# A change to a kernel

A Trainium2 kernel in raw Bass. Each change is traced through the code before it is run; then its result is given, and at the end why.

## The inputs

From the reference program:

~~~python
D_MODEL = 2048
BATCH = 1
SEQ = 256
DEPTH = 1
CHUNK = 64
MIX_WIDTH = D_MODEL
POOL_WIDTH = MIX_WIDTH // 2
POOL_WINDOWS = (2, 4, 8, 16)
POOL_GROUP = POOL_WIDTH // len(POOL_WINDOWS)
HGRN_WIDTH = MIX_WIDTH - POOL_WIDTH
HGRN_HEAD_DIM = 128
HGRN_HEADS = HGRN_WIDTH // HGRN_HEAD_DIM
IN_WIDTH = POOL_WIDTH + 4 * HGRN_WIDTH
D_FF = 4 * D_MODEL
EPS = 1e-6
GRID_W = 64
CTX_LEN = 256
N_MIXERS = 3
N_MOD = 6
NEG_INF = -1e30
D_FF_2 = 5632
FFN_CONV = 3
CHUNK_2 = 128
A_WIDTH = 2 * D_MODEL
A_GROUPS = 16
NA_HEADS = 16
NA_HEAD_DIM = D_MODEL // NA_HEADS
NA_KH_MAX = 8
NA_KW = 16
RNN_WIDTH = D_MODEL
RNN_HEADS = 16
RNN_HEAD_DIM = RNN_WIDTH // RNN_HEADS
RNN_CONV = 4
RG_C = 8.0
N_A_LAYERS = (DEPTH + N_MIXERS - 1) // N_MIXERS
N_B_LAYERS = (DEPTH + N_MIXERS - 2) // N_MIXERS
N_C_LAYERS = (DEPTH + N_MIXERS - 3) // N_MIXERS
_drawn_inputs = setup_inputs
def setup_inputs(seed=0):
    out = dict(first_inputs(seed))
    for name, value in second_inputs(seed + 1).items():
        if name != "x":
            out[name + "_2"] = value
    return out
def setup_inputs(seed=0):
    import zlib
    import numpy as np
    out = dict(_drawn_inputs(seed))
    spreads = {}
    factors = {'pool_b': 4.947,
     'ada_b_2': 2.673,
     'ffn_conv_b_2': 7.666,
     'a_g_v_2': 3.61,
     'a_b_s_2': 2.764}
    for name, (base, spread) in spreads.items():
        noise = np.random.default_rng([zlib.crc32(name.encode()), seed]).standard_normal(out[name].shape)
        drawn = base * np.exp(spread * noise) if base else spread * noise
        out[name] = jnp.asarray(drawn.astype(out[name].dtype))
    for name, factor in factors.items():
        out[name] = (out[name] * factor).astype(out[name].dtype)
    return out
~~~

## The kernel

This version passes the check below. Parts that the changes do not touch are left out, as marked.

~~~python
import concourse.bass as bass
from concourse import mybir
from contextlib import ExitStack
F32 = mybir.dt.float32
F32R = mybir.dt.float32r
I32 = mybir.dt.int32
ACT = mybir.ActivationFunctionType
ALU = mybir.AluOpType
AX = mybir.AxisListType
P = 128
T = 256
D = 2048
KT = D // P
NC = 512
MT = NC // P
UK = 2
UW = UK * NC
RING = 4
# ... lines 19 to 34 left out
G_MLP = 14
G_AV = G_MLP + 32
G_AU = G_AV + 8
G_FF = G_AU + 16
# ... lines 39 to 45 left out
ADA_PER_VEC = 32
H_A, H_F = 16, 24
S_X, S_MIX, S_X1, S_MLP, S_X2, S_ATT, S_END = range(7)
# ... lines 49 to 64 left out
def build(nc, xt, wstream, astream, adab, gains, rows, gvrow, cwp, bsp, wsT, poolw, poolp, lbl, masks, corr,
          eye_in, out):
    ctx = ExitStack()
    with ctx:
        ctx.enter_context(nc.sbuf_tensor("slab", [P, SPAN // 4], F32))
# ... lines 70 to 76 left out
        def place(name, offset, shape, dt=F32):
            return nc.alloc_sbuf_tensor_at(name, shape, dt, offset=offset)
        sem = lambda n: ctx.enter_context(nc.semaphore(n))
        KB = 1024
# ... lines 81 to 83 left out
        xs = place("xs", region(32 * KB), [P, KT, 2 * T], F32R)
        o_hs = region(32 * KB)
        hs = place("hs", o_hs, [P, KT, 2 * T], F32R)
# ... lines 87 to 90 left out
        o_vs = region(4 * KB)
        o_t = region(10 * KB)
        xn = place("xn", o_t, [P, 3, 2, T])
        rsw = place("rsw", o_t, [P, 2, P])
# ... lines 95 to 100 stand in the diff
        acc = place("acc", o_out, [P, 2, D])
        ws = place("ws", o_out, [P, 16, P])
        gate2 = place("gate2", o_out + 8 * KB, [P, D])
        vtok = place("vtok", o_v, [P, 2, AV])
# ... lines 105 to 107 left out
        zt = place("zt", o_v + 16 * KB, [P, MT, T])
        gt = place("gt", o_v + 20 * KB, [P, MT, T])
        zs = place("zs", o_v + 24 * KB, [P, 2, MT, T])
# ... lines 111 to 145 left out
        ones = place("ones", region(512), [P, P])
# ... lines 147 to 154 left out
        rs = place("rs", region(64), [P, 7, 2])
# ... lines 156 to 163 left out
        bank = [ctx.enter_context(nc.psum_tensor(f"bank{i}", [P, NC], F32)) for i in range(4)]
        mis = [ctx.enter_context(nc.psum_tensor(f"mis{i}", [P, NC], F32)) for i in range(4)]
# ... lines 166 to 180 left out
        unit_used = sem("unit_used")
        bank_free = sem("bank_free")
        tok_ready = sem("tok_ready")
        tr_done = sem("tr_done")
        hid_hi = sem("hid_hi")
        hid_lo = sem("hid_lo")
# ... lines 187 to 197 left out
        y_ready = sem("y_ready")
# ... lines 199 to 201 left out
        ss_ready = sem("ss_ready")
        var_ready = sem("var_ready")
        sd_ready = sem("sd_ready")
        rs_ready = sem("rs_ready")
# ... lines 206 to 211 stand in the diff
        xs_hi = sem("xs_hi")
        xs_lo = sem("xs_lo")
        tile_t = sem("tile_t")
        tile_hi = sem("tile_hi")
# ... lines 216 to 256 left out
        def span_at(l):
            return 4 * T - 2 * (4 * T // LEVELS[l])
        def halves(ap, m):
            return ap.rearrange("p (n s m) -> p n s m", s=2, m=m)
# ... lines 261 to 267 stand in the diff
            if j == G_DT:
                return first_unit(j) + 10
            return G_OUT * GU + 12 if j == G_OUT else first_unit(j) + units_of(j)
        block = ctx.enter_context(nc.Block())
        @block.sync
        def _(sp):
# ... lines 274 to 283 left out
            def row(r, dst):
                sp.dma_start(dst[:, :], rows[r:r + 1, :].to_broadcast([P, D])).then_inc(row_arrived[r], 16)
            def spatial_part(g):
                sp.dma_start(ws[:, 2 * g:2 * g + 2, :], wsT[:, 2 * g:2 * g + 2, :]).then_inc(ws_arrived, 16)
            def gv_part(g):
                sp.dma_start(gvb[:, :], gvrow[0:1, g * NC:(g + 1) * NC].to_broadcast([P, NC])).then_inc(gv_arrived, 16)
# ... lines 290 to 347 left out
        def _(pe):
# ... lines 349 to 392 left out
            def token_half(src, kt0, n, last, o, b):
                slot = n % RING
                h = slice(b * P, (b + 1) * P)
                l = slice(T + b * P, T + (b + 1) * P)
                for k in range(UK):
                    c = slice(k * NC, (k + 1) * NC)
# ... lines 399 to 406 left out
            def group(j, src, token=True, wait=None, between=None, by_halves=False, second=None):
                n, units = first_unit(j), units_of(j)
                if j >= 2:
                    pe.wait_ge(bank_free, 2 * j if j == G_FF else 2 * j - 2)
                for u in range(units):
                    if wait:
                        pe.wait_ge(*wait(u))
                    if by_halves and u == units - 1:
                        last_unit(src, UK * u, n + u, [sum_bank(j, b)[:, :] for b in range(2)])
# ... lines 416 to 422 stand in the diff
                    if between:
                        between(u)
            def to_features(z, i):
# ... lines 426 to 431 left out
                elif i >= 4:
                    pe.wait_ge(tm_ready, 7 * (z - 2) + i - 4) if i > 4 else pe.wait_ge(tile_t, 2 * (z - 2) + 2)
                for k in range(2):
                    for b in range(2):
                        o = mis[i % 4][:, k * T + b * P:k * T + (b + 1) * P]
# ... lines 437 to 442 left out
            def normed(z):
                def wait(u):
                    if z < 2:
                        return xs_lo, 8 * z + u + 1
                    return (xs_lo, 16 + 7 * (z - 2) + u) if u else (tile_lo, 2 * (z - 2) + 1)
                return wait
            def entering(z):
                def between(u):
                    if u + 3 < 8:
                        to_features(z, u + 3)
                return between
# ... lines 454 to 461 stand in the diff
                                          t1[:, b, m * P:(m + 1) * P], eye[:, :])
                    if m % 2:
                        mm.then_inc(tr_done, 1)
            def level(hf, it):
                m, b = LEVELS[it - 1], mis[it % 2]
# ... lines 467 to 473 left out
                else:
                    pe.wait_ge(h_both, hf * (len(LEVELS) - 1) + it)
                    for h in range(4):
                        k = slice(h * P, (h + 1) * P)
# ... lines 478 to 480 left out
            def diagonal(hf):
# ... lines 482 to 484 left out
                for s in range(8):
                    h, tt = s // 2, s % 2
                    mm = pe.matmul(mis[2 + tt][:, h * P:(h + 1) * P], kk[:, h * T + tt * P:h * T + (tt + 1) * P],
                                   qq[:, 4 * hf + h, tt * P:(tt + 1) * P], start=True, stop=True)
                mm.then_inc(h_sc, 1)
            def turn():
                pe.wait_ge(h_evac, 2 * ITEMS)
                pe.wait_ge(bank_free, 12)
# ... lines 493 to 495 left out
            def weigh():
                pe.wait_ge(h_turned, 2)
                for hh in range(HEADS):
                    hf, h = hh // 4, hh % 4
                    c = slice(h * P, (h + 1) * P)
                    v = [vv[:, s, hh * P:(hh + 1) * P] for s in range(2)]
                    pe.matmul(mis[hf][:, c], sc[:, hf, 0, h, :], v[0], start=True, stop=True)
                    pe.matmul(mis[2 + hf][:, c], sc[:, hf, 2, h, :], v[0], start=True, stop=False)
                    mm = pe.matmul(mis[2 + hf][:, c], sc[:, hf, 1, h, :], v[1], start=False, stop=True)
                mm.then_inc(h_o, 1)
            def pool():
# ... lines 507 to 509 left out
                for e in range(POOLT):
                    for k in range(2):
                        mm = pe.matmul(mis[e // 2][:, (e % 2) * T:(e % 2 + 1) * T],
# ... lines 513 to 515 left out
            def heads_to_features(hf):
                pe.wait_ge(h_y, hf + 1)
                pe.wait_ge(mix_t, 4)
                for hh in range(4 * hf, 4 * hf + 4):
                    for b in range(2):
                        mm = pe.transpose(mis[hh // 2][:, (hh % 2) * T + b * P:(hh % 2) * T + (b + 1) * P],
                                          oo[:, b, hh * P:(hh + 1) * P], eye[:, :])
                    if hh % 2:
                        mm.then_inc(h_tr, 1)
# ... lines 525 to 532 stand in the diff
            pe.wait_ge(cst, 1)
            busy(12, ones)
            pe.wait_ge(first_arrived, 32)
            enter(0)
            work = {}
            for hf, j0 in ((0, 2), (1, 4)):
                for it in range(ITEMS):
                    work[(j0 + (it + ITEM_AT) // GU, (it + ITEM_AT) % GU)] = (hf, it)
            for j in range(G_OUT):
                def between(u, j=j):
# ... lines 543 to 549 stand in the diff
                    if (j, u) == (6, 1):
                        turn()
                    if (j, u) == (6, 3):
                        weigh()
                    if (j, u) == (8, 5):
                        pool()
                    if (j, u) == (9, 6):
                        heads_to_features(0)
                group(j, xs, token=j in (4, 5, 8, 9), wait=normed(0), between=between)
            for i in range(2 * GU):
                g, u = i // (GU // 2) % 2, i % (GU // 2) + i // GU * (GU // 2)
                if u == 0:
                    pe.wait_ge(bank_free, 2 * (G_OUT + g) - 2)
                pe.wait_ge(mix_lo, u + 1)
                token_unit(hs, UK * u, G_OUT * GU + i, u == 0, u == GU - 1, bank[2 * g:2 * g + 2])
                if i == 5:
                    heads_to_features(1)
            for g in (2, 3):
                group(G_OUT + g, hs, by_halves=g == 3)
            pe.wait_ge(mix_lo, 8)
            busy(14, eye)
# ... lines 571 to 592 stand in the diff
                def between(u, g=g):
                    if g == 0:
                        entering(2)(u)
                group(G_AV + g, xs, wait=normed(2), between=between, second=None if g else (tile_lo, 2))
# ... lines 597 to 603 stand in the diff
                                       start=True, stop=True)
                mm.then_inc(mixs_ready, 1)
            for half in range(2):
                for p in range(4):
                    g = 4 * half + p
# ... lines 609 to 615 stand in the diff
                            spatial(g)
                    group(G_AU + 8 * half + p, xs, wait=normed(2), between=between)
                for g in range(4):
# ... lines 619 to 625 stand in the diff
            enter(3)
            for c in range(3):
                ups = 8 if c < 2 else 6
                for p in range(ups):
                    group(G_FF + 12 * c + p, xs, token=False, wait=normed(3),
                          between=entering(3) if c == 0 and p == 0 else None,
                          second=None if c or p else (tile_lo, 4))
                if c < 2:
                    for g in range(4):
                        group(G_FF + 12 * c + ups + g, hs, wait=lambda u: (hid_lo, 2 * (H_F + 4 * c) + u + 1))
            hid = lambda u: (hid_lo, 2 * (H_F + 8) + u + 1)
            for i in range(2 * DTU):
                g, u = (i // 4 % 2, i % 4) if i < 8 else ((i - 8) // 2, 4 + i % 2)
                j = G_DT + g
                if u == 0:
                    pe.wait_ge(bank_free, 2 * j - 2)
                pe.wait_ge(*hid(u))
                token_unit(hs, UK * u, first_unit(G_DT) + i, u == 0, u == DTU - 1, [sum_bank(j, b) for b in range(2)])
            group(G_DT + 2, hs, wait=hid)
            j = G_DT + 3
            pe.wait_ge(bank_free, 2 * j - 2)
            for u in range(2):
                token_unit(hs, UK * u, first_unit(j) + u, u == 0, False, [sum_bank(j, b) for b in range(2)])
            for u in range(2, DTU):
                pe.wait_ge(lo_ready, first_unit(j) + u + 1)
                mm = token_half(hs, UK * u, first_unit(j) + u, u == DTU - 1, sum_bank(j, 0)[:, :], 0)
            mm.then_inc(half_ready, 1)
            for u in range(2, DTU):
                token_half(hs, UK * u, first_unit(j) + u, u == DTU - 1, sum_bank(j, 1)[:, :], 1).then_inc(unit_used, 1)
        @block.scalar
        def _(act):
# ... lines 657 to 664 left out
            def square_sum(dst, src, total):
# ... lines 666 to 668 left out
                act.activation(dst, src, ACT.Square, accum_out=total).then_inc(sq_step, 1)
            def split(n):
# ... lines 671 to 676 left out
                act.activation(whi[:, slot, :], raw[:, slot, :], ACT.Copy).then_inc(hi_ready, 1)
            def body(j, evac, after=None, done=0, last=True):
                units = units_of(j)
                for i in range(units):
                    if i == units - 1 and evac:
                        evac()
                    if i >= done and (last or i < units - 1):
                        split(first_unit(j) + RING + i)
                    if after:
                        after(i)
            def sqrt_table():
                act.activation(cell(), one[:, :], ACT.Sqrt)
            def sums_read(s):
                act.activation(cell(), one[:, :], ACT.Copy).then_inc(ss_ready, 1)
            def root(s):
                act.wait_ge(var_ready, s + 1)
                act.activation(sd[:, s, :], var[:, s, :], ACT.Sqrt, bias=eps[:, :], scale=1.0 / D
                               ).then_inc(sd_ready, 1)
            def feature_tmp(z, i):
# ... lines 696 to 700 left out
                for k in range(2):
                    t = 2 * i + k
                    ins = act.activation(t1[:, i % 2, k * T:(k + 1) * T], mis[i % 4][:, k * T:(k + 1) * T], ACT.Identity,
                                         scale=geff[:, t:t + 1], bias=mod[:, 2 * (z - 2), t:t + 1])
                ins.then_inc(tm_ready, 1)
            def scaled_features(z, j, after):
                for i in range(8):
                    act.wait_ge(xt_done, 8 * z + i + 1)
                    for k in range(2):
                        t = 2 * i + k
                        ins = act.activation(xs[:, t, 0:T], mis[i % 4][:, k * T:(k + 1) * T], ACT.Copy,
                                             scale=gain[:, z, t:t + 1])
                    ins.then_inc(xs_hi, 1)
                    after(i)
                    if 2 <= i < 2 + RING:
                        split(first_unit(j) + RING + i - 2)
            def features(z, j, first=None):
                act.wait_ge(xt_done, 8 * z + 1)
                for k in range(2):
                    o = t1[:, 0, k * T:(k + 1) * T]
                    act.activation(o, mis[0][:, k * T:(k + 1) * T], ACT.Identity, scale=geff[:, k:k + 1],
                                   bias=mod[:, 2 * (z - 2), k:k + 1]).then_inc(tile_t, 1)
                    act.wait_ge(tile_t, 2 * (z - 2) + k + 1)
                    act.activation(xs[:, k, 0:T], o, ACT.Copy).then_inc(tile_hi, 1)
                for i in range(8):
                    if 0 < i < 7:
                        feature_tmp(z, i + 1)
                    if i:
                        act.wait_ge(tm_ready, 7 * (z - 2) + i)
                        act.activation(xs[:, 2 * i:2 * i + 2, 0:T], tiles(t1[:, i % 2, :]), ACT.Copy).then_inc(xs_hi, 1)
                    if i == 0:
                        feature_tmp(z, 1)
                    if first:
                        first(i)
                    if 2 <= i < 2 + RING:
# ... lines 736 to 742 stand in the diff
                act.wait_ge(bank_free, 4 * hf + 4)
                if hf:
                    act.wait_ge(h_ff, 1)
                act.activation(sgf[:, :], fg[:, 4 * hf:4 * hf + 4, :], ACT.Sigmoid).then_inc(h_sg, 1)
            def both(hf, it):
# ... lines 748 to 753 left out
                for a in range(2):
                    ins = act.activation(o[:, :, :, a, :], k[:, :, a, :, a, :], ACT.Copy)
# ... lines 756 to 759 left out
            def head_squares(hf):
                act.wait_ge(h_og, hf + 1)
                c = slice(hf * NC, (hf + 1) * NC)
                act.activation(sq8[:, :, c], oo[:, :, c], ACT.Square).then_inc(h_sq, 1)
                sqrt_table()
            def head_roots(hf):
                act.wait_ge(h_ss, hf + 1)
                h4 = slice(4 * hf, 4 * hf + 4)
                act.activation(hv[:, :, h4], hv[:, :, h4], ACT.Sqrt, bias=eps[:, :], scale=1.0 / HD).then_inc(h_sd, 1)
# ... lines 769 to 773 left out
            def mix_heads(i):
                act.wait_ge(h_tr, i + 1)
                for k in range(2):
                    hh = 2 * i + k
                    ins = act.activation(hs[:, 8 + hh, 0:T], mis[i][:, k * T:(k + 1) * T], ACT.Copy,
                                         scale=pp[:, 2, hh:hh + 1])
# ... lines 780 to 801 left out
            for j in range(G_OUT):
                def after(i, j=j):
                    if (j, i) == (0, 4):
                        root(S_X)
                    if (j, i) == (1, 0):
                        act.wait_ge(rsb_made, 1)
                        act.activation(rsb[:, :], mis[3][:, 0:T], ACT.Copy).then_inc(rsb_ready, 1)
# ... lines 809 to 815 left out
                    if (j, i) == (6, 1):
                        act.wait_ge(h_turn, 1)
                        for c in range(2):
                            act.activation(vv[:, 1, c * NC:(c + 1) * NC], mis[c][:, :], ACT.Copy).then_inc(h_turned, 1)
# ... lines 820 to 840 left out
                def evac(j=j):
# ... lines 842 to 846 left out
                    act.wait_ge(rs_ready, S_X + 1)
                    act.wait_ge(bank_free, 2 * j)
                    act.wait_ge(unit_used, evac_at(j))
                    for b in range(2):
                        act.activation(dst[:, b, :], bank[2 * (j % 2) + b][:, :], kind, scale=rs[:, S_X, b:b + 1]
                                       ).then_inc(bank_free, 1)
                body(j, evac if j in (4, 5, 8, 9) else None, after=after, done=RING if j == 0 else 0)
            def mix_squares(g):
# ... lines 855 to 857 left out
                for b in range(2):
                    if g == 3 and b == 0:
                        act.wait_ge(half_ready, 1)
                    elif g == 3:
                        act.wait_ge(unit_used, evac_at(j))
                    square_sum(t0[:, b, :], bank[2 * (j % 2) + b][:, :], ssq[:, S_MIX, b, g:g + 1])
                if g == 3:
                    sums_read(S_MIX)
            for g in range(4):
                def after(i, g=g):
# ... lines 868 to 877 left out
                body(G_OUT + g, (lambda g=g: mix_squares(g)) if g else None, after=after, last=g < 3)
            root(S_MIX)
            split(first_unit(G_MLP) + RING - 1)
            scaled_features(1, G_MLP, lambda i: None)
# ... lines 882 to 898 stand in the diff
                    square_sum(wide[:, 0:NC], acc[:, b, g * NC:(g + 1) * NC], ssq[:, S_MLP, b, g:g + 1])
                if g == 3:
                    sums_read(S_MLP)
            for q in range(4):
# ... lines 903 to 922 stand in the diff
                         last=not (q == 3 and g == 3))
            root(S_MLP)
            for c in range(4):
# ... lines 926 to 929 left out
            root(S_X2)
            split(first_unit(G_AV) + RING - 1)
            features(2, G_AV)
            def gelu_v(j, g):
                act.wait_ge(unit_used, evac_at(j))
                for b in range(2):
                    dst = vtok[:, b, g * NC:(g + 1) * NC]
                    act.activation(dst, bank[2 * (j % 2) + b][:, :], ACT.Gelu_apprx_tanh).then_inc(bank_free, 1)
                    act.wait_ge(bank_free, 2 * j + b + 1)
                    square_sum(t0[:, b, :], dst, ssv[:, b, g:g + 1])
            for g in range(8):
                body(G_AV + g, lambda: gelu_v(G_AV + g, g), done=RING if g == 0 else 0)
            act.activation(cell(), one[:, :], ACT.Copy).then_inc(ssv_ready, 1)
            act.wait_ge(var_v, 1)
            act.activation(rv[:, :], rv[:, :], ACT.Sqrt, bias=eps[:, :], scale=1.0 / AV).then_inc(sd_v, 1)
# ... lines 945 to 951 stand in the diff
            def gated_squares(s, g, before):
                for b in range(2):
                    act.wait_ge(gx_ready, before + 2 * g + b + 1)
# ... lines 955 to 957 left out
            for half in range(2):
                for p in range(4):
                    g = 4 * half + p
                    body(G_AU + 8 * half + p, lambda: gelu_u(G_AU + 8 * half + p, g),
                         after=lambda i: hidden_hi(H_A + g - 1, 4 * (p - 1), 2) if i == 3 and p else None)
                for g in range(4):
                    def after(i, g=g):
                        if i == 3 and g == 0:
                            hidden_hi(H_A + 4 * half + 3, 12, 2)
                        if half and g == 3 and i == 5:
                            sqrt_table()
                    body(G_AU + 8 * half + 4 + g, (lambda g=g: gated_squares(S_ATT, g, 0)) if half else None,
                         after=after, last=not (half and g == 3))
            root(S_ATT)
            split(first_unit(G_FF) + RING - 1)
            features(3, G_FF)
            def low_parts(j):
                act.wait_ge(unit_used, evac_at(j))
                for m in range(MT):
                    act.activation(zs[:, j % 2, m, :], (bank, mis)[j % 2][m][:, T:], ACT.Copy).then_inc(zl_ready, 1)
            def centre(j, pair, off):
                if off == 0:
                    act.wait_ge(hid_lo, 2 * (H_F + pair))
                for b in range(2):
                    act.wait_ge(bank_free, 2 * j + b + 1)
# ... lines 983 to 997 left out
            def value(i, j, pair, tile):
                if i == 0:
                    centre(j, pair, FF2T)
                if i in (2, 3):
                    b = i - 2
                    act.wait_ge(prod_ready, pair * 2 + b + 1)
                    act.activation(hs[:, tile + 2 * b:tile + 2 * b + 2, 0:T], tiles(t1[:, b, :]), ACT.Copy
                                   ).then_inc(hid_hi, 1)
            for c in range(3):
                ups = 8 if c < 2 else 6
                for p in range(ups // 2):
                    j, pair = G_FF + 12 * c + 2 * p, 4 * c + p
                    body(j, None, after=lambda i: value(i, j - 1, pair - 1, 4 * (p - 1)) if p else None,
                         done=RING if j == G_FF else 0)
# ... lines 1012 to 1014 left out
                for g in range(4):
                    def after(i, g=g):
# ... lines 1017 to 1023 left out
            for b in range(2):
# ... lines 1025 to 1030 left out
                act.wait_ge(rs_ready, S_END + 1 + b)
# ... lines 1032 to 1034 left out
        def _(dve):
# ... lines 1036 to 1047 left out
            def ada(k):
                v, t, half = k // ADA_PER_VEC, k % ADA_PER_VEC // 2, k % 2
# ... lines 1050 to 1054 left out
            def body(j, evac, after=None, done=0, last=True, before=None):
                units = units_of(j)
                for i in range(units):
                    if before:
                        before(i)
                    if i == units - 1 and evac:
                        evac()
                    if i >= done and (last or i < units - 1):
                        split(first_unit(j) + RING + i)
                    if (k := ada_tile(j, i)) is not None:
                        ada(k)
                    if after:
                        after(i)
            def ada_take(v, behind):
# ... lines 1069 to 1071 left out
                dve.tensor_tensor(mod[:, v, :], asum[:, :], ab[:, v, :], ALU.add).then_inc(mod_ready, 1)
            def variance(s, w):
                dve.wait_ge(ss_ready, s + 1)
                dve.tensor_reduce(var[:, s, :], ssq[:, s, :, 0:w], AX.X, ALU.add).then_inc(var_ready, 1)
            def inverse(s):
                dve.wait_ge(sd_ready, s + 1)
                dve.reciprocal(rs[:, s, :], sd[:, s, :]).then_inc(rs_ready, 1)
                dve.wait_ge(rs_ready, s + 1)
# ... lines 1080 to 1092 left out
            def first_lo(z):
                for k in range(2):
                    dve.wait_ge(tile_hi, 2 * (z - 2) + k + 1)
                    dve.tensor_tensor(xs[:, k, T:2 * T], t1[:, 0, k * T:(k + 1) * T], xs[:, k, 0:T].bitcast(F32),
                                      ALU.subtract).then_inc(tile_lo, 1)
            def features_lo(z, i):
                dve.wait_ge(xs_hi, 16 + 7 * (z - 2) + i)
                dve.tensor_tensor(xs[:, 2 * i:2 * i + 2, T:2 * T], tiles(t1[:, i % 2, :]),
                                  xs[:, 2 * i:2 * i + 2, 0:T].bitcast(F32), ALU.subtract).then_inc(xs_lo, 1)
# ... lines 1102 to 1122 left out
            def hidden_lo(hg, tile, pair):
                for m in range(2):
                    dve.wait_ge(hid_hi, 2 * hg + m + 1)
                    c = slice(tile + 2 * m, tile + 2 * m + 2)
                    dve.tensor_tensor(hs[:, c, T:2 * T], tiles(mis[pair + m][:, :]), hs[:, c, 0:T].bitcast(F32),
                                      ALU.subtract).then_inc(hid_lo, 1)
            def prep(hf):
# ... lines 1130 to 1145 left out
                dve.tensor_tensor(qe[:, :], qh, fft[:, :], ALU.mult).then_inc(h_ops, 1)
            def grow(hf, it):
# ... lines 1148 to 1162 left out
                dve.tensor_tensor(q, q, of[:, :, 0, :].to_broadcast([P, n, m]), ALU.mult).then_inc(h_ops, 1)
# ... lines 1164 to 1184 left out
            def pooled(part):
                if part == 0:
                    dve.wait_ge(bank_free, 16)
# ... lines 1188 to 1218 left out
            def gate_heads(hf):
                c = slice(hf * NC, (hf + 1) * NC)
                dve.wait_ge(bank_free, 2 * (8 + hf) + 2)
                dve.wait_ge(h_oc, 1)
                dve.tensor_tensor(oo[:, :, c], oo[:, :, c], sgt[:, :, c], ALU.mult).then_inc(h_og, 1)
# ... lines 1224 to 1245 left out
            def bounds():
# ... lines 1247 to 1250 left out
                dve.tensor_tensor(lb2[:, 1, :], lb2[:, 1, :], lbm[:, :], ALU.subtract).then_inc(lb_s, 1)
# ... lines 1252 to 1266 left out
            def scaled_out(j):
                dve.wait_ge(rsb_ready, 1)
                dve.wait_ge(bank_free, 2 * j)
                dve.wait_ge(unit_used, evac_at(j))
                f = rsb[:, :].rearrange("p (o t) -> p o t", o=1).to_broadcast([P, 2, T])
                for b in range(2):
                    dve.tensor_tensor(dsts[j](b), tiles(bank[2 * (j % 2) + b][:, :]), f, ALU.mult).then_inc(bank_free, 1)
            for j in range(G_OUT):
                def after(i, j=j):
# ... lines 1276 to 1283 left out
                    if (j, i) == (0, 5):
# ... lines 1285 to 1287 left out
                        ins.then_inc(rsw_ready, 1)
# ... lines 1289 to 1321 left out
            def take_mix(g):
                j = G_OUT + g
                for b in range(2):
                    dve.wait_ge(sq_step, SQ_MIX + 2 * g + b + 1)
                    dve.tensor_tensor(acc[:, b, g * NC:(g + 1) * NC], bank[2 * (j % 2) + b][:, :],
                                      gmix[:, g * NC:(g + 1) * NC], ALU.mult).then_inc(bank_free, 1)
            for g in range(4):
                def after(i, g=g):
# ... lines 1330 to 1338 left out
                    if i == 19:
                        dve.wait_ge(sig_ready, 1)
                        link(dve.tensor_tensor(silu_c[:, :], silu_c[:, :], sig_c[:, :], ALU.mult))
# ... lines 1342 to 1344 left out
                body(G_OUT + g, (lambda g=g: take_mix(g)) if g else None, after=after, last=g < 3)
            variance(S_MIX, 4)
            inverse(S_MIX)
            dve.wait_ge(bank_free, 2 * G_MLP)
            def joined(i):
                if i < 2:
                    normed_sum(S_MIX, i * T, T).then_inc(xn_ready, 1)
# ... lines 1352 to 1365 stand in the diff
                    dve.wait_ge(unit_used, evac_at(j))
                for b in range(2):
                    if g == 3 and b == 0:
                        dve.wait_ge(half_ready, 2)
# ... lines 1370 to 1376 stand in the diff
                    dve.tensor_tensor(o, o, gmlp[:, g * NC:(g + 1) * NC], ALU.mult).then_inc(bank_free, 1)
            for q in range(4):
# ... lines 1379 to 1396 stand in the diff
                            if q == 2:
                                dve.wait_ge(row_arrived[ROW_MLP], 16)
                            if q == 3:
                                dve.scalar_tensor_tensor(out=geff[:, :], in0=mod[:, 1, :], scalar=1.0, in1=gain[:, 2, :],
                                                         op0=ALU.add, op1=ALU.mult)
                    body(j, (lambda: take_mlp(j, g)) if q == 3 else (lambda: add_up(j, q, g)), after=after,
                         last=not (q == 3 and g == 3))
            variance(S_MLP, 4)
            inverse(S_MLP)
            dve.wait_ge(bank_free, 2 * G_AV)
            for h in range(2):
                for b in range(2):
                    o = x[:, b, h * 1024:(h + 1) * 1024]
                    dve.scalar_tensor_tensor(out=o, in0=acc[:, b, h * 1024:(h + 1) * 1024], scalar=rs[:, S_MLP, b:b + 1],
                                             in1=o, op0=ALU.mult, op1=ALU.add).then_inc(x_new, 1)
            variance(S_X2, 2)
            inverse(S_X2)
            dve.wait_ge(x_new, 4)
            features(2, lambda i: normalised(2, S_X2, i), G_AV,
                     then=lambda i: split(first_unit(G_AV) + RING - 1) if i == 0 else None)
            for g in range(8):
                body(G_AV + g, None, done=RING if g == 0 else 0,
                     after=lambda i: ada_take(3, first_unit(G_AV + 1) + RING + i) if (g, i) == (1, 7) else None)
            dve.wait_ge(ssv_ready, 1)
            dve.tensor_reduce(rv[:, :], ssv[:, :, :], AX.X, ALU.add).then_inc(var_v, 1)
            dve.wait_ge(sd_v, 1)
            link(dve.reciprocal(rv[:, :], rv[:, :]))
            def scaled_v(g):
# ... lines 1425 to 1427 left out
                for b in range(2):
                    ins = dve.scalar_tensor_tensor(out=vs[:, b, :], in0=vtok[:, b, g * NC:(g + 1) * NC],
                                                   scalar=rv[:, b:b + 1], in1=gvb[:, :], op0=ALU.mult, op1=ALU.mult)
# ... lines 1431 to 1437 stand in the diff
                        c = slice(s * T, (s + 1) * T)
                        ins = dve.scalar_tensor_tensor(out=t1[:, b, c], in0=mis[b][:, c],
                                                       scalar=bs[:, 2 * g + s:2 * g + s + 1], in1=t0[:, b, c],
                                                       op0=ALU.add, op1=ALU.mult)
                ins.then_inc(tok_ready, 1)
            def gated_last(j, g, gate):
                for b in range(2):
# ... lines 1445 to 1449 left out
                    dve.tensor_tensor(t0[:, b, :], sum_bank(j, b)[:, :], gate[:, g * NC:(g + 1) * NC], ALU.mult
                                      ).then_inc(bank_free, 1)
                    dve.wait_ge(bank_free, 2 * j + b + 1)
                    dve.tensor_tensor(o, o, t0[:, b, :], ALU.add).then_inc(gx_ready, 1)
            def gated(j, g, gate, squared):
                dve.wait_ge(unit_used, evac_at(j))
                for b in range(2):
                    dve.tensor_tensor(t0[:, b, :], sum_bank(j, b)[:, :], gate[:, g * NC:(g + 1) * NC], ALU.mult
                                      ).then_inc(bank_free, 1)
                for b in range(2):
                    o = x[:, b, g * NC:(g + 1) * NC]
                    dve.wait_ge(bank_free, 2 * j + b + 1)
                    ins = dve.tensor_tensor(o, o, t0[:, b, :], ALU.add)
                    if squared:
                        ins.then_inc(gx_ready, 1)
            for half in range(2):
                for p in range(4):
                    g, j = 4 * half + p, G_AU + 8 * half + p
                    def after(i, p=p, g=g):
# ... lines 1469 to 1475 left out
                for g in range(4):
                    j = G_AU + 8 * half + 4 + g
                    def after(i, j=j, g=g):
# ... lines 1479 to 1482 left out
                    body(j, (lambda: gated_last(j, g, gate2)) if half and g == 3 else (lambda: gated(j, g, gate2, half)),
                         after=after, last=not (half and g == 3))
# ... lines 1485 to 1491 left out
            def sums_of_parts(j, pair, off):
                for m in range(MT):
                    z = zs[:, j % 2, m, :]
                    dve.wait_ge(zl_ready, (2 * pair + (1 if off else 0)) * MT + m + 1)
                    ins = dve.tensor_tensor(z, (bank, mis)[j % 2][m][:, 0:T], z, ALU.add)
                    if m % 2:
                        ins.then_inc(bank_free, 1)
# ... lines 1499 to 1511 left out
            def gate(i, j, pair):
                if i < 2:
                    taps(i, j, pair, 0)
                elif i < 4:
# ... lines 1516 to 1518 left out
                    dve.tensor_tensor(g2, g2, zt[:, 2 * b:2 * b + 2, :], ALU.mult).then_inc(gate_ready, 1)
# ... lines 1520 to 1523 left out
            def product_lo(b, pair, tile):
                dve.wait_ge(hid_hi, 2 * (H_F + pair) + b + 1)
                c = slice(tile + 2 * b, tile + 2 * b + 2)
                dve.tensor_tensor(hs[:, c, T:2 * T], tiles(t1[:, b, :]), hs[:, c, 0:T].bitcast(F32), ALU.subtract
                                  ).then_inc(hid_lo, 1)
# ... lines 1529 to 1534 left out
            for c in range(3):
                ups = 8 if c < 2 else 6
                for p in range(ups // 2):
                    j, pair = G_FF + 12 * c + 2 * p, 4 * c + p
                    body(j, None, after=lambda i: value(i, j - 1, pair - 1, 4 * (p - 1)) if p else None,
                         done=RING if j == G_FF else 0)
# ... lines 1541 to 1543 left out
                for g in range(4):
                    jd = G_FF + 12 * c + ups + g
                    def after(i, g=g):
# ... lines 1547 to 1561 left out
            for b in range(2):
# ... lines 1563 to 1566 left out
                dve.tensor_tensor(t0[:, b, :], sum_bank(j, b)[:, :], gate5[:, last], ALU.mult).then_inc(bank_free, 1)
                dve.wait_ge(bank_free, 2 * j + b + 1)
                dve.tensor_tensor(x[:, b, last], x[:, b, last], t0[:, b, :], ALU.add).then_inc(gx_ready, 1)
                dve.wait_ge(ss_ready, S_END + 1 + b)
                dve.tensor_reduce(var[:, S_END, b:b + 1], ssq[:, S_END, b:b + 1, :], AX.X, ALU.add).then_inc(var_ready, 1)
                dve.wait_ge(sd_ready, S_END + 1 + b)
                dve.reciprocal(rs[:, S_END, b:b + 1], sd[:, S_END, b:b + 1]).then_inc(rs_ready, 1)
                dve.wait_ge(rs_ready, S_END + 1 + b)
# ... lines 1575 to 1661 left out
~~~

## The check

Each version is built for the chip and then run in the instruction-level simulator with its race detector on. The run must end, and the outputs must be finite and agree with the reference within bounds. A version can fail by a data race, a semaphore race, a deadlock, NaN or inf, wrong values, a read of memory that it has not written, or a refusal by the build. The simulator fills memory that was never written with NaN and refuses most reads of bytes that still belong to an earlier tile.

## Change 1, to the kernel above

~~~diff
--- before.py
+++ after.py
@@ -95,6 +95,8 @@
         rsb = place("rsb", o_t + KB, [P, T])
         t0 = place("t0", o_t + 2 * KB, [P, 2, NC])
         t1 = place("t1", o_t + 6 * KB, [P, 2, NC])
+        up_t = place("up_t", o_t + 2 * KB, [P, MT, T])
+        up_r = place("up_r", o_t + 6 * KB, [P, MT, T])
         gvb = place("gvb", o_t, [P, NC])
         wide = place("wide", o_vs, [P, 2 * NC])
         vs = place("vs", o_vs, [P, 2, NC])
@@ -206,6 +208,9 @@
         xn_ready = sem("xn_ready")
         xt_done = sem("xt_done")
         tm_ready = sem("tm_ready")
+        up_low = sem("up_low")
+        up_relu = sem("up_relu")
+        up_square = sem("up_square")
         rsw_ready = sem("rsw_ready")
         rsb_made = sem("rsb_made")
         rsb_ready = sem("rsb_ready")
@@ -261,7 +266,7 @@
         def tiles(ap):
             return ap.rearrange("p (a t) -> p a t", a=2)
         def sum_bank(j, b):
-            if j < G_FF:
+            if not (G_MLP <= j < G_AV or j >= G_FF):
                 return bank[2 * (j % 2) + b]
             return (bank, mis)[j % 2][b]
         def evac_at(j):
@@ -416,7 +421,7 @@
                     elif token:
                         token_unit(src, UK * u, n + u, u == 0, u == units - 1, [sum_bank(j, b) for b in range(2)],
                                    None if u else second)
-                    elif j >= G_FF:
+                    elif j >= G_MLP:
                         wide_unit(UK * u, n + u, u == 0, u == units - 1, (bank, mis)[j % 2], None if u else second)
                     else:
                         feature_unit(UK * u, n + u, u == 0, u == units - 1, 2 * (j % 2))
@@ -454,8 +459,8 @@
             def enter(z):
                 for i in range(3):
                     to_features(z, i)
-            def hidden_to_features(hg, pair):
-                pe.wait_ge(tok_ready, hg + 1)
+            def hidden_to_features(g, pair):
+                pe.wait_ge(tok_ready, g + 1)
                 for m in range(MT):
                     for b in range(2):
                         mm = pe.transpose(mis[pair + m // 2][:, (m % 2) * T + b * P:(m % 2) * T + (b + 1) * P],
@@ -525,8 +530,8 @@
             def busy(times, operand):
                 for _ in range(times):
                     pe.matmul(mis[3][:, 0:P], operand[:, :], operand[:, :], start=True, stop=True)
-            def rs_row():
-                pe.wait_ge(rsw_ready, 1)
+            def rs_row(n):
+                pe.wait_ge(rsw_ready, n)
                 for b in range(2):
                     mm = pe.matmul(mis[3][:, b * P:(b + 1) * P], rsw[:, b, :], eye[:, :], start=True, stop=True)
                 mm.then_inc(rsb_made, 1)
@@ -543,7 +548,7 @@
                     if j == 0:
                         entering(0)(u)
                         if u == 7:
-                            rs_row()
+                            rs_row(1)
                     if (j, u) in work:
                         hf, it = work[(j, u)]
                         level(hf, it) if it else diagonal(hf)
@@ -571,22 +576,16 @@
             enter(1)
             for q in range(4):
                 for p in range(4):
-                    j, hg = G_MLP + 8 * q + p, 4 * q + p
-                    def between(u, q=q, p=p, hg=hg):
+                    j = G_MLP + 8 * q + p
+                    def between(u, q=q, p=p):
                         if q == 0 and p == 0:
                             entering(1)(u)
-                        if u == 2 and p:
-                            if hg >= 3:
-                                pe.wait_ge(hid_lo, 2 * (hg - 2))
-                            hidden_to_features(hg - 1, 2 * ((hg - 1) % 2))
-                    group(j, xs, wait=normed(1), between=between)
+                            if u == 6:
+                                rs_row(2)
+                    group(j, xs, token=False, wait=normed(1), between=between)
                 for g in range(4):
                     j = G_MLP + 8 * q + 4 + g
-                    def between(u, q=q, g=g):
-                        if g == 0 and u == 2:
-                            pe.wait_ge(hid_lo, 2 * (4 * q + 2))
-                            hidden_to_features(4 * q + 3, 2)
-                    group(j, hs, wait=lambda u: (hid_lo, 8 * q + u + 1), between=between, by_halves=q == 3 and g == 3)
+                    group(j, hs, wait=lambda u: (hid_lo, 8 * q + u + 1), by_halves=q == 3 and g == 3)
             busy(42, eye)
             enter(2)
             for g in range(8):
@@ -597,7 +596,7 @@
             def spatial(g):
                 pe.wait_ge(vs_ready, g + 1)
                 if g:
-                    pe.wait_ge(tok_ready, H_A + g)
+                    pe.wait_ge(tok_ready, g)
                 for b in range(2):
                     for s in range(2):
                         mm = pe.matmul(mis[b][:, s * T:(s + 1) * T], ws[:, 2 * g + s, :], vs[:, b, s * T:(s + 1) * T],
@@ -609,7 +608,7 @@
                     def between(u, p=p, g=g):
                         if u == 2 and p:
                             pe.wait_ge(hid_lo, 2 * (H_A + g - 1))
-                            hidden_to_features(H_A + g - 1, 2)
+                            hidden_to_features(g - 1, 2)
                         if u == 4:
                             if not g:
                                 pe.wait_ge(ws_arrived, 16 * 8)
@@ -619,7 +618,7 @@
                     def between(u, g=g):
                         if g == 0 and u == 2:
                             pe.wait_ge(hid_lo, 2 * (H_A + 4 * half + 3))
-                            hidden_to_features(H_A + 4 * half + 3, 2)
+                            hidden_to_features(4 * half + 3, 2)
                     group(G_AU + 8 * half + 4 + g, hs, wait=lambda u: (hid_lo, 2 * (H_A + 4 * half) + u + 1),
                           between=between, by_halves=half == 1 and g == 3)
             busy(18, eye)
@@ -736,7 +735,7 @@
                         split(first_unit(j) + RING + i - 2)
             def hidden_hi(hg, tile, pair):
                 for m in range(2):
-                    act.wait_ge(tr_done, 2 * hg + m + 1)
+                    act.wait_ge(tr_done, 2 * (hg - H_A) + m + 1)
                     act.activation(hs[:, tile + 2 * m:tile + 2 * m + 2, 0:T], tiles(mis[pair + m][:, :]), ACT.Copy
                                    ).then_inc(hid_hi, 1)
             def prep(hf):
@@ -882,17 +881,19 @@
             def x_squares(s, h):
                 for b in range(2):
                     square_sum(wide[:, :], x[:, b, h * 1024:(h + 1) * 1024], ssq[:, s, b, h:h + 1])
-            def relu2(j, hg):
+            def up_low_parts(j, hg):
                 act.wait_ge(unit_used, evac_at(j))
                 if hg:
-                    act.wait_ge(tr_done, 2 * hg)
-                for b in range(2):
-                    act.activation(t0[:, b, :], bank[2 * (j % 2) + b][:, :], ACT.Relu, scale=rs[:, S_X1, b:b + 1]
-                                   ).then_inc(bank_free, 1)
-                for b in range(2):
-                    act.wait_ge(bank_free, 2 * j + b + 1)
-                    ins = act.activation(t1[:, b, :], t0[:, b, :], ACT.Square)
-                ins.then_inc(tok_ready, 1)
+                    act.wait_ge(hid_lo, 2 * hg)
+                for m in range(MT):
+                    act.activation(up_t[:, m, :], (bank, mis)[j % 2][m][:, T:], ACT.Copy).then_inc(up_low, 1)
+            def up_squares(hg, tile):
+                act.wait_ge(up_relu, hg + 1)
+                act.activation(t0[:, :, :], t1[:, :, :], ACT.Square).then_inc(up_square, 1)
+                act.wait_ge(up_square, hg + 1)
+                for m in range(2):
+                    act.activation(hs[:, tile + 2 * m:tile + 2 * m + 2, 0:T], up_t[:, 2 * m:2 * m + 2, :], ACT.Copy
+                                   ).then_inc(hid_hi, 1)
             def y_squares(g):
                 for b in range(2):
                     act.wait_ge(y_ready, 2 * g + b + 1)
@@ -903,20 +904,23 @@
                 for p in range(4):
                     j, hg = G_MLP + 8 * q + p, 4 * q + p
                     def after(i, j=j, p=p, hg=hg):
-                        if j == G_MLP and i in (4, 5):
-                            x_squares(S_X1, i - 4)
-                            if i == 5:
+                        if j == G_MLP and i in (3, 4):
+                            x_squares(S_X1, i - 3)
+                            if i == 4:
                                 sums_read(S_X1)
-                        if j == G_MLP and i == 6:
+                        if j == G_MLP and i == 5:
                             root(S_X1)
-                            act.wait_ge(rs_ready, S_X1 + 1)
-                        if i == 3 and p:
-                            hidden_hi(hg - 1, 4 * (p - 1), 2 * ((hg - 1) % 2))
-                    body(j, lambda: relu2(j, hg), after=after, done=RING if j == G_MLP else 0)
+                        if i == 1 and p:
+                            up_squares(hg - 1, 4 * (p - 1))
+                    body(j, None, after=after, done=RING if j == G_MLP else 0)
+                    if j == G_MLP:
+                        act.wait_ge(rsb_made, 2)
+                        act.activation(rsb[:, :], mis[3][:, 0:T], ACT.Copy).then_inc(rsb_ready, 1)
+                    up_low_parts(j, hg)
                 for g in range(4):
                     def after(i, q=q, g=g):
-                        if i == 3 and g == 0:
-                            hidden_hi(4 * q + 3, 12, 2)
+                        if i == 1 and g == 0:
+                            up_squares(4 * q + 3, 12)
                         if q == 3 and g == 3 and i == 5:
                             sqrt_table()
                     body(G_MLP + 8 * q + 4 + g, (lambda g=g: y_squares(g)) if q == 3 else None, after=after,
@@ -945,7 +949,7 @@
             def gelu_u(j, g):
                 act.wait_ge(unit_used, evac_at(j))
                 if g:
-                    act.wait_ge(tok_ready, H_A + g)
+                    act.wait_ge(tok_ready, g)
                 for b in range(2):
                     act.activation(t0[:, b, :], bank[2 * (j % 2) + b][:, :], ACT.Gelu_apprx_tanh
                                    ).then_inc(bank_free, 1)
@@ -1352,14 +1356,34 @@
                 elif i % 2 == 0:
                     normed_sum(S_MIX, i * T, NC).then_inc(xn_ready, 2)
             features(1, joined, G_MLP, first=lambda i: split(first_unit(G_MLP) + RING - 1) if i == 0 else None)
+            def up_sums(j, hg):
+                for m in range(MT):
+                    dve.wait_ge(up_low, hg * MT + m + 1)
+                    ins = dve.tensor_tensor(up_t[:, m, :], (bank, mis)[j % 2][m][:, 0:T], up_t[:, m, :], ALU.add)
+                    if m % 2:
+                        ins.then_inc(bank_free, 1)
+            def up_relus(j, hg):
+                dve.wait_ge(bank_free, 2 * j + 2)
+                dve.wait_ge(rsb_ready, 2)
+                if hg:
+                    dve.wait_ge(up_square, hg)
+                f = rsb[:, :].rearrange("p (o t) -> p o t", o=1).to_broadcast([P, MT, T])
+                dve.scalar_tensor_tensor(out=up_r[:, :, :], in0=up_t[:, :, :], scalar=0.0, in1=f,
+                                         op0=ALU.max, op1=ALU.mult).then_inc(up_relu, 1)
+            def up_lo(hg, tile):
+                for m in range(2):
+                    dve.wait_ge(hid_hi, 2 * hg + m + 1)
+                    c = slice(tile + 2 * m, tile + 2 * m + 2)
+                    dve.tensor_tensor(hs[:, c, T:2 * T], up_t[:, 2 * m:2 * m + 2, :], hs[:, c, 0:T].bitcast(F32),
+                                      ALU.subtract).then_inc(hid_lo, 1)
             def add_up(j, q, g):
                 dve.wait_ge(unit_used, evac_at(j))
                 for b in range(2):
                     o = acc[:, b, g * NC:(g + 1) * NC]
                     if q:
-                        ins = dve.tensor_tensor(o, bank[2 * (j % 2) + b][:, :], o, ALU.add)
+                        ins = dve.tensor_tensor(o, sum_bank(j, b)[:, :], o, ALU.add)
                     else:
-                        ins = dve.tensor_copy(o, bank[2 * (j % 2) + b][:, :])
+                        ins = dve.tensor_copy(o, sum_bank(j, b)[:, :])
                     ins.then_inc(bank_free, 1)
             def take_mlp(j, g):
                 if g < 3:
@@ -1370,7 +1394,7 @@
                     elif g == 3:
                         dve.wait_ge(unit_used, evac_at(j))
                     o = acc[:, b, g * NC:(g + 1) * NC]
-                    dve.tensor_tensor(o, bank[2 * (j % 2) + b][:, :], o, ALU.add).then_inc(y_ready, 1)
+                    dve.tensor_tensor(o, sum_bank(j, b)[:, :], o, ALU.add).then_inc(y_ready, 1)
                 for b in range(2):
                     o = acc[:, b, g * NC:(g + 1) * NC]
                     dve.wait_ge(sq_step, SQ_MLP + 2 * g + b + 1)
@@ -1379,18 +1403,26 @@
                 for p in range(4):
                     j, hg = G_MLP + 8 * q + p, 4 * q + p
                     def after(i, j=j, p=p, hg=hg):
+                        if j == G_MLP and i == 4:
+                            variance(S_X1, 2)
                         if j == G_MLP and i == 5:
-                            variance(S_X1, 2)
-                        if j == G_MLP and i == 6:
                             inverse(S_X1)
-                        if i == 3 and p:
-                            hidden_lo(hg - 1, 4 * (p - 1), 2 * ((hg - 1) % 2))
+                            for b in range(2):
+                                ins = dve.tensor_scalar(rsw[:, b, :], ones[:, :], rs[:, S_X1, b:b + 1], None, ALU.mult)
+                            ins.then_inc(rsw_ready, 1)
+                        if i == 0 and p:
+                            up_relus(j - 1, hg - 1)
+                        if i == 2 and p:
+                            up_lo(hg - 1, 4 * (p - 1))
                     body(j, None, after=after, done=RING if j == G_MLP else 0)
+                    up_sums(j, hg)
                 for g in range(4):
                     j = G_MLP + 8 * q + 4 + g
                     def after(i, j=j, q=q, g=g):
-                        if i == 3 and g == 0:
-                            hidden_lo(4 * q + 3, 12, 2)
+                        if i == 0 and g == 0:
+                            up_relus(j - 1, 4 * q + 3)
+                        if i == 2 and g == 0:
+                            up_lo(4 * q + 3, 12)
                         if g == 3 and i == 4:
                             if q < 3:
                                 ada_take(q, first_unit(j) + RING + i)
@@ -1431,7 +1463,7 @@
                 ins.then_inc(vs_ready, 1)
             def spatial_gate(j, g):
                 dve.wait_ge(mixs_ready, g + 1)
-                dve.wait_ge(tr_done, 2 * (H_A + g))
+                dve.wait_ge(tr_done, 2 * g)
                 for b in range(2):
                     dve.wait_ge(bank_free, 2 * j + b + 1)
                     for s in range(2):
~~~

### Trace

1. Hunks in order.
- Places: `up_t` at `o_t + 2 * KB` and `up_r` at `o_t + 6 * KB`, over `t0` and `t1`.
- Semaphores `up_low`, `up_relu`, `up_square`.
- `sum_bank`: groups 14 to 45 (G_MLP to G_AV-1) now use `(bank, mis)[j % 2][b]`.
- `group`: token=False with j >= G_MLP goes to `wide_unit`.
- `hidden_to_features(g)` and `tok_ready` are renumbered without H_A.
- `rs_row(n)`; the first call passes 1.
- PE MLP loop: wide up groups, `rs_row(2)` at u == 6 of group 14, transposes and their `hid_lo` waits gone.
- `spatial` and its callers renumbered; ACT `hidden_hi` waits `tr_done` less 2*H_A.
- ACT `relu2` becomes `up_low_parts` and `up_squares`; the S_X1 root moves one unit earlier; a second copy of mis[3] into `rsb`.
- `gelu_u` renumbered.
- DVE `up_sums`, `up_relus`, `up_lo`; `add_up` and `take_mlp` through `sum_bank`; rsw build at i == 5; `spatial_gate` renumbered.

2. Places. `up_t` is [P,4,256] fp32, 4 KiB, exactly `t0`; `up_r` is exactly `t1`. `xn` covers o_t to o_t+6 KiB and so overlaps `rsw` (0 to 1 KiB), `rsb` (1 to 2 KiB) and `up_t`. The DVE writes `rsw` in `after(5)` of body 14, behind `features(1, ...)`, whose last low parts need transposes already evacuated. `xn` is not in use by then.

3. Does wide group 14 start too early? It takes bank[0..3], and `pe.wait_ge(bank_free, 2 * j if j == G_FF else 2 * j - 2)` gives 26, which does not cover group 13 in bank[2], bank[3]. However, unit 0 waits `xs_lo` 9, and the DVE passes `dve.wait_ge(bank_free, 2 * G_MLP)` = 28 before raising the `xn_ready` behind it. That DVE wait orders group 13's evacuation before the first wide write.

4. Does `rs_row(2)` deadlock? PE waits `rsw_ready` 2 after unit 6. DVE body i = 5 splits unit first+9, whose slot was unit first+5, already used. DVE `variance` at i=4 needs `ss_ready` from ACT at i=4; ACT `root` at i=5 needs `var_ready`; DVE `inverse` at i=5 needs `sd_ready`. None needs unit 7. The chain finishes.

5. Does `rs_row(2)` overwrite mis[3] while feature pair 7 is read from it? `entering(1)` sends i=7 there at u=4. The DVE's `rsw` increment follows its own features for i=7, which follow ACT's high part. VectorE's queue is strict FIFO, and `inverse` carries waits in between, so those reads precede `rsw_ready` 2.

6. Who guards mis[3] afterwards? ACT reads it here, after the whole of `body(j, None, ...)` for j = 14:
`act.wait_ge(rsb_made, 2)` then `act.activation(rsb[:, :], mis[3][:, 0:T], ACT.Copy).then_inc(rsb_ready, 1)`.
The next PE group is 15, odd, `(bank, mis)[1]`, so `wide_unit` gets mis[0..3]. All four are needed: `up_sums` reads `(bank, mis)[j % 2][m]` for m to 3.
Group 15 waits `bank_free` 2*15-2 = 28, met before group 14 began. Its `wait` for u=0 is `xs_lo` 9, also long met. `second` is None. `between` does nothing for p=1.

7. Could the weight ring order them? Group 15 unit 0 is unit first(14)+8. ACT splits it at i=4 (`first_unit(j) + RING + i`), and DVE does so in its own i=4. Both precede the copy. ACT's body still has to do i=5, 6 and 7. At i=7 it splits unit first+11 into the slot of unit first+7, which is free only once PE has used unit first+7. So the `rsb` copy is queued behind a split which itself waits for the end of group 14, just when PE is free to issue first+8 into the mis banks. Only unit first+12, group 15's u=4, needs a split behind the copy, and by then units first+8 to first+11 have written mis[3]. The split's and `wide_unit`'s inner lines are left out, but the ring of four fixes this distance.

8. What about the old code's first use, `rs_row(1)` at u=7 of group 0? There groups 1, 2, ... write `bank` only, while mis[3] is next used by `diagonal`, and ACT copies in (1, 0). The new wide groups remove that separation. Nothing in group 15 waits on `rsb_ready` or on group 14's `bank_free` 30.
The PE write with start and the ACT read touch the same bank and all quadrants, with no order. The Trainium skill's PSUM page says such an overlap raises a collision error and can return wrong read data; it asks for a semaphore guard by bank and quadrant. If the matmul lands first, `rsb` holds partial products instead of 1/rms.

9. Remaining `up_*` chain. hg=0: `up_low` reaches 4; `up_sums` waits 1 to 4 and raises `bank_free` twice, to 30. Group 16 waits 30, so bank[0..3] is safe. `up_relus` waits `bank_free` 30 and `rsb_ready` 2, and writes `t1`. `up_squares` waits `up_relu` 1, writes `up_t`, then fills hs. `up_lo` brings `hid_lo` to 2. hg=1: `up_low_parts` waits `hid_lo` 2 before rewriting `up_t`. hg=15 behaves alike and ends at `hid_lo` 32 = 2*H_A, as before.

10. hs reuse. `up_squares(4, 0)` runs in group 23's body after i=1, whose split needs units of group 23 used, past down groups 18 to 21. The removed transposes leave no hs hazard.

11. Tail. Group 45 is odd and sums in mis[0], mis[1]; group 46 takes bank[0], bank[1] with `bank_free` 90, covering group 44. `enter(2)` writes mis after the DVE's `bank_free` 2*G_AV wait behind its `xn`; the exact wait lines are left out. `busy(42, eye)` uses mis[3], last held by group 41, released by group 43's wait of 84.

12. Renumbering. Up groups no longer raise `tok_ready` or `tr_done`, so counts fall by 16 and 32; `gelu_u`, `spatial`, `hidden_hi` and `spatial_gate` all drop exactly that. The arithmetic max(up,0)*rs, then square, equals the former relu with scale.

13. Forecast. The counts and deadlock questions close. The fault is the ACT read of mis[3] for `rsb` against group 15's first wide unit, unordered on every schedule and placed by the ring where both are live. The race detector should meet it before any output comparison, with wrong values only as its consequence.

Verdict before the run: it fails with a data race (chance of passing: 5 in 100).

### Result

The version failed with a data race.

~~~text
PsumBankConflict: PSUM bank conflict (core 0): Activation READ(mis3) and the earlier PE WRITE(mis3) both use PSUM bank 7, partitions 0-31, and nothing orders them: the earlier instruction is PE instruction #2296 and engine Activation is only synchronized with PE instructions through #2280.
Prior Instruction I-4838 :  PE Matmult out=[dt.float32@mis3_set:[[512, 128], [1, 256]]] in=[dt.float32r@xs_52_set+512:[[8192, 128], [1, 256]], dt.float32r@wlo_51_set+896:[[4096, 128], [1, 128]]] start_tensor_calc=False stop_tensor_calc=False tile_size=(128, 128) tile_position=(0, 0)  update:S[unit_used]++1
Current Instruction I-16825 : ACT Activation wait:S[rsb_made]>=2 out=[dt.float32@rsb_57_set:[[256, 128], [1, 256]]] in=[dt.float32@mis3_set:[[512, 128], [1, 256]], 0, 1, 0] func=ActivationFunctionType.Copy  update:S[rsb_ready]++1
~~~

## Why change 1 failed

Another version passed the same check. Against the failing version:

~~~diff
--- before.py
+++ after.py
@@ -582,6 +582,8 @@
                             entering(1)(u)
                             if u == 6:
                                 rs_row(2)
+                    if q == 0 and p == 1:
+                        pe.wait_ge(rsb_ready, 2)
                     group(j, xs, token=False, wait=normed(1), between=between)
                 for g in range(4):
                     j = G_MLP + 8 * q + 4 + g
@@ -889,7 +891,7 @@
                     act.activation(up_t[:, m, :], (bank, mis)[j % 2][m][:, T:], ACT.Copy).then_inc(up_low, 1)
             def up_squares(hg, tile):
                 act.wait_ge(up_relu, hg + 1)
-                act.activation(t0[:, :, :], t1[:, :, :], ACT.Square).then_inc(up_square, 1)
+                act.activation(up_t[:, :, :], up_r[:, :, :], ACT.Square).then_inc(up_square, 1)
                 act.wait_ge(up_square, hg + 1)
                 for m in range(2):
                     act.activation(hs[:, tile + 2 * m:tile + 2 * m + 2, 0:T], up_t[:, 2 * m:2 * m + 2, :], ACT.Copy
@@ -910,12 +912,12 @@
                                 sums_read(S_X1)
                         if j == G_MLP and i == 5:
                             root(S_X1)
+                        if j == G_MLP and i == 6:
+                            act.wait_ge(rsb_made, 2)
+                            act.activation(rsb[:, :], mis[3][:, 0:T], ACT.Copy).then_inc(rsb_ready, 1)
                         if i == 1 and p:
                             up_squares(hg - 1, 4 * (p - 1))
                     body(j, None, after=after, done=RING if j == G_MLP else 0)
-                    if j == G_MLP:
-                        act.wait_ge(rsb_made, 2)
-                        act.activation(rsb[:, :], mis[3][:, 0:T], ACT.Copy).then_inc(rsb_ready, 1)
                     up_low_parts(j, hg)
                 for g in range(4):
                     def after(i, q=q, g=g):
~~~

The second `rs_row` call, `rs_row(2)`, puts the 1/rms row in mis[3]. ACT reads it with `act.activation(rsb[:, :], mis[3][:, 0:T], ACT.Copy)` only after the whole of `body(j, None, ...)` for group 14. Group 15 is now wide and odd, so it uses `(bank, mis)[1]`, mis[0..3]. Its printed waits are `bank_free` 28 and `xs_lo` 9, both already met, and ACT's split of its first weight unit comes before the copy; none covers the copy. Waiting on `rsb_made` orders the copy only after `rs_row`, so a later PE write is unordered with it: ACT is synchronized through #2280 and the write is #2296. That matmul reads xs at +512 (tile 1) and wlo at +896 (second tile, fourth column block, slot 0) and updates `unit_used`, so it is likely the end of group 15's first unit.

Before the change, MLP groups summed only in `bank`, and no row was put in mis[3] there.

The added `pe.wait_ge(rsb_ready, 2)` before group 15 cures the race. Moving the copy to i == 6 makes the wait short, but alone it would still leave group 15's first units unordered with the copy. The rule is in the message and the Trainium skill's PSUM page: two engines in one bank and quadrant need ordering. A chip would be harmed too: a collision can give wrong reads, and a matmul landing first replaces the row.

The trace in hindsight. The forecast was right, and steps 6 and 7 decided it.

In step 7, "by then units first+8 to first+11 have written mis[3]" holds for the moment when PE reaches unit first+12. It does not mean that they always write before the copy, which can also finish first. The ring argument leans on the left-out lines of `split`.

Step 9 names the wrong tensors. "writes `t1`" should be `out=up_r[:, :, :]`, and "writes `up_t`" should be `t0[:, :, :]`. The bytes coincide; the run stopped too early to show whether the checker accepts the mixed names.

The message settles the missing order on mis[3]. It also bears out step 4: ACT had passed its wait for `rsb_made` 2, so `rs_row(2)` finished without a deadlock. Steps 9 to 12 remain not run for this version.

To carry over. When a change widens a matmul group's PSUM banks, list every other reader of the added banks, and check that the group's first write waits on that reader's completion, not only on the group's own `bank_free` count.
